# A change to a kernel

A Trainium2 kernel in raw Bass. Each change is traced through the code before it is run; then its result is given, and at the end why.

## The inputs

From the reference program:

~~~python
D_MODEL = 1024
BATCH = 1
SEQ = 1024
DEPTH = 1
DEC_BATCH = 1
DEC_SEQ = 1024
PAST_LEN = 128
MIX_W = D_MODEL
POOL_W = MIX_W // 2
N_POOL = 4
POOL_GROUP = POOL_W // N_POOL
POOL_WINDOWS = (2, 4, 8, 16)
HEAD_DIM = 64
N_HEADS = (MIX_W - POOL_W) // HEAD_DIM
N_KV = 2
GROUP = N_HEADS // N_KV
Q_W = N_HEADS * HEAD_DIM
KV_W = N_KV * HEAD_DIM
IN_W = POOL_W + Q_W + 2 * KV_W
AX_DIM = HEAD_DIM // 2
ROPE_THETA = 10000.0
GRID_W = 64
Q_BLOCK = 128
D_FF = ((8 * D_MODEL // 3 + 255) // 256) * 256
PLE_DIM = 256
EPS = 1e-6
kernel_name = "hybrid_pool_gqa_axial_encoder"
_drawn_inputs = setup_inputs
def setup_inputs(seed: int = 0) -> dict:
    key = jax.random.key(seed)
    ks = jax.random.split(key, 24)
    f32 = jnp.float32
    def nrm(k, shape, scale):
        return jax.random.normal(k, shape, f32) * scale
    def gain(k, shape):
        return 1.0 + 0.05 * jax.random.normal(k, shape, f32)
    return {
        "x_prompt": nrm(ks[0], (BATCH, SEQ, D_MODEL), 1.0),
        "x_sample": nrm(ks[1], (DEC_BATCH, DEC_SEQ, D_MODEL), 1.0),
        "p_prompt": nrm(ks[2], (DEPTH, BATCH, SEQ, PLE_DIM), 1.0),
        "p_sample": nrm(ks[3], (DEPTH, DEC_BATCH, DEC_SEQ, PLE_DIM), 1.0),
        "ln_mix_pre": gain(ks[4], (DEPTH, D_MODEL)),
        "ln_mix_post": gain(ks[5], (DEPTH, D_MODEL)),
        "w_in": nrm(ks[6], (DEPTH, D_MODEL, IN_W), D_MODEL ** -0.5),
        "pool_w": nrm(ks[7], (DEPTH, N_POOL, POOL_GROUP, POOL_GROUP), POOL_GROUP ** -0.5),
        "pool_scale": gain(ks[8], (DEPTH, POOL_W)),
        "q_norm": gain(ks[9], (DEPTH, HEAD_DIM)),
        "k_norm": gain(ks[10], (DEPTH, HEAD_DIM)),
        "w_out": nrm(ks[11], (DEPTH, MIX_W, D_MODEL), MIX_W ** -0.5),
        "ln_ffn_pre": gain(ks[12], (DEPTH, D_MODEL)),
        "ln_ffn_post": gain(ks[13], (DEPTH, D_MODEL)),
        "w_gate": nrm(ks[14], (DEPTH, D_MODEL, D_FF), D_MODEL ** -0.5),
        "w_up": nrm(ks[15], (DEPTH, D_MODEL, D_FF), D_MODEL ** -0.5),
        "w_down": nrm(ks[16], (DEPTH, D_FF, D_MODEL), D_FF ** -0.5),
        "w_ple_proj": nrm(ks[17], (DEPTH, PLE_DIM, D_MODEL), PLE_DIM ** -0.5),
        "w_ple_gate": nrm(ks[18], (DEPTH, D_MODEL, D_MODEL), D_MODEL ** -0.5),
        "b_ple_gate": nrm(ks[19], (DEPTH, D_MODEL), 0.02),
    }
def setup_inputs(seed=0):
    import zlib
    import numpy as np
    out = dict(_drawn_inputs(seed))
    spreads = {}
    factors = {'q_norm': 8.0, 'k_norm': 8.0, 'b_ple_gate': 29.053}
    for name, (base, spread) in spreads.items():
        noise = np.random.default_rng([zlib.crc32(name.encode()), seed]).standard_normal(out[name].shape)
        drawn = base * np.exp(spread * noise) if base else spread * noise
        out[name] = __import__('jax').numpy.asarray(drawn.astype(out[name].dtype))
    for name, factor in factors.items():
        out[name] = (out[name] * factor).astype(out[name].dtype)
    return out
~~~

## The kernel

This version passes the check below. Parts that the changes do not touch are left out, as marked.

~~~python
import itertools
from collections import namedtuple
from contextlib import ExitStack, contextmanager
import numpy as np
import concourse.bass as bass
from concourse import mybir
F32 = mybir.dt.float32
F32R = mybir.dt.float32r
BF16 = mybir.dt.bfloat16
ALU = mybir.AluOpType
ACT = mybir.ActivationFunctionType
AX = mybir.AxisListType
P = 128
D = 1024
SEQ = 1024
NSEQ = 2
KT = D // P
NT = SEQ // P
# ... lines 19 to 34 left out
CH = 512
NCH = NSEQ * SEQ // CH
# ... lines 37 to 42 left out
NJ = DFF // P // 2
# ... lines 44 to 52 left out
        for part in range(len(DPART)):
# ... lines 54 to 56 left out
UNITS = ffn_units()
NU = len(UNITS)
NST = NU * NP
LASTP = len(DPART) - 1
FIRST_OF = {u.fill: u.n for u in reversed(UNITS)}
NG = NJ
# ... lines 63 to 67 left out
EV_OUT = tuple(evict_counts(k) for k in range(3))
# ... lines 69 to 74 left out
def fill_pieces(f):
    nk = UNITS[FIRST_OF[f]].nk
    return [(k, min(2, nk - k)) for k in range(0, nk, 2)]
FILL_USE = {}
PIECES = 0
for _f in (0, 5):
    FILL_USE[_f] = PIECES
    PIECES += NP * len(fill_pieces(_f))
POST_SQ = PIECES
PIECES += KT
# ... lines 85 to 96 stand in the diff
    return 16 * len(range(slot, uses, 3))
class Signal:
    def __init__(self, sem, start=0):
        self.sem, self.base, self.count = sem, start, 0
    def by(self, ins, n=1):
        ins.then_inc(self.sem, n)
# ... lines 103 to 136 left out
def encoder_layer(nc, x, p, ident_d, cos_d, sin_d, edge_d, g_mix_pre, g_mix_post, w_in, pool_w,
                  pool_scale, q_norm, k_norm, w_out, g_ffn_pre, g_ffn_post, w_gate, w_up, w_down,
                  w_proj, w_pgate, b_pgate, y):
    x1t_d = nc.dram_tensor("x1_turned", (NCH, P, KT, CH), F32, kind="Internal").ap()
    h2f_d = nc.dram_tensor("h2_forms", (NSEQ, P, NP, KG, CH), F32, kind="Internal").ap()
    fff_d = nc.dram_tensor("ff_forms", (NSEQ, P, NP, NJ, 2, CH), F32, kind="Internal").ap()
    f_d = nc.dram_tensor("f_turned", (NSEQ, P, KT, SEQ), F32, kind="Internal").ap()
    x2_d = nc.dram_tensor("x2_turned", (NSEQ, P, KT, SEQ), F32, kind="Internal").ap()
    x2s_d = nc.dram_tensor("x2_split", (P, KT, 2, 2, CH), F32, kind="Internal").ap()
    e_d = nc.dram_tensor("e_turned", (NSEQ, P, KT, SEQ), F32, kind="Internal").ap()
    top = ExitStack()
    with top:
        def sem(name):
            return top.enter_context(nc.semaphore(name))
        def sb(stack, name, shape, dt=F32):
            return stack.enter_context(nc.sbuf_tensor(name, shape, dt))
        ps = top.enter_context(nc.psum_tensor("ps", [P, 8, 512], F32))
# ... lines 154 to 156 left out
        gpost2 = sb(top, "gpost2", [P, KT])
# ... lines 158 to 252 left out
        cs3 = sb(s_y, "cs3", [P, SEQ])
        sb(s_y, "gate_raw", [P, 4 * CH])
# ... lines 255 to 261 left out
        sb(s_ring, "ring_front", [P, 2 * 4 * CH])
        xr = sb(s_ring, "xr", [P, 2, SEQ])
        s_ring.close()
        ring = sb(two, "ring", [P, 3, 2, 2, CH], F32R)
        s_praw = ExitStack()
        ptok = sb(s_praw, "ptok", [P, NSEQ, NT, PLE])
        pwraw = sb(s_praw, "pwraw", [P, 2, D])
        s_praw.close()
        ev = sb(two, "ev", [P, 3, 2, CH])
# ... lines 271 to 276 stand in the diff
        s_eo = ExitStack()
        eo = sb(s_eo, "eo", [P, 2, SEQ])
        s_eo.close()
        sumsq = sb(two, "sumsq", [P, SEQ])
        s_sum = ExitStack()
        sumhl = sb(s_sum, "sumhl", [P, 2, CH], F32R)
        s_sum.close()
        rnorm = sb(two, "rnorm", [P, SEQ])
        two.close()
        def acc_tile(b):
            return racc[:, b, KG - 1] if b < NP else rest[:]
        def x2_row(s, k):
            if s == 0:
                return reg[:, k, 0:2] if k < NP else reg[:, 1, 2:4]
            return reg[:, (0, 2, 3, 4, 5, 6)[k], 2:4] if k < 6 else ring[:, k - 6]
        GSLOT = (2 * NU) % 3
# ... lines 293 to 299 stand in the diff
            "x_turned", "ht_hi", "ht_split", "kv_done", "u_done", "q_done", "v_hi", "k_raw",
            "v_split", "u_out", "q_out", "u_turned", "u_stored", "k_stack", "k_turned", "k_stored",
# ... lines 302 to 304 left out
            "xd_in0", "xd_in1", "gains_in", "a_turned", "c_hi", "c_split", "mix_c0", "mix_done",
            "m_sum", "m_root", "mix_read", "x1_ready", "x1_sum", "x1_root", "h2_ready", "x1_turned", "x1_out",
# ... lines 307 to 315 left out
            "g_hi", "g_split", "gate_done", "proj_done", "sig_done", "prod_done", "y_ready",
            "y_turned", "y_out", "y_st0", "y_st1", "x2_hi", "x2_split", "x2_free", "fb_in", "xb_in0", "xb_in1",
            "sq_done0", "fx_done",
            "pads_set")}
        later = {**{f"op_in{i}": ("strip_in" + str(i + 2), 48 if i < 3 else 32) for i in range(6)},
                 "op_in6": ("xd_in0", 16 * NT), "fhi_out0": ("xd_in1", 16 * NT),
                 "fhi_out1": ("x1_stored", 16 * NSEQ * NT), "x2_row": ("raw_in0", 176), "e_out0": ("raw_in1", 176),
# ... lines 323 to 329 stand in the diff
        def at_least(name, n):
            return on(name), later[name][1] + n
# ... lines 332 to 364 left out
        def _(sp):
# ... lines 366 to 463 left out
            def stage_in(use, src):
                if use >= 3:
                    sp.wait_ge(S["stg_free"], use - 2)
                dst = stg[:, use % 3, 0:src.shape[1] * src.shape[2]]
                sp.dma_start(dst.rearrange("p (k n) -> p k n", n=src.shape[2]), src)\
                    .then_inc(S[f"stg_in{use % 3}"], 16)
            def fill_in(f, i):
                s, part = divmod(f, 5)
                if part:
                    k0, nk = DPART0[part - 1], DPART[part - 1]
                    sp.wait_ge(S["step_done"], NP * (FIRST_OF[f] - 1) + i + 1)
                    sp.dma_start(reg[:, i, 0:nk].rearrange("p k e n -> p k (e n)").bitcast(F32),
                                 fff_d[s, :, FORM[i], k0:k0 + nk].rearrange("p k e n -> p k (e n)"))\
                        .then_inc(on(f"op_in{i}"), 16)
# ... lines 478 to 480 left out
            def forms_landed(f):
                s, part = divmod(f, 5)
                pairs = DPART0[part - 1] + DPART[part - 1]
                for k in (1, 2):
                    sp.wait_ge(S[f"ev_out{k}"], 16 * EV_OUT[k][FIRST_OF[5 * s] + pairs])
                sp.wait_ge(S["g11_out"], 16 * (NG * s + pairs))
                for k in range(3):
                    sp.wait_ge(*at_least(f"fhi_out{k}", hi_landed(k, HI_USES * (NG * s + pairs))))
            def ff_rows(u, at, forms, e):
                return fff_d[u.seq, :, at:at + forms, u.j, e, :]
            def hi_out(u, r):
                n = NG * u.seq + u.j
                slot = (HI_USES * n + r) % 3
                if r < 4:
                    sp.wait_ge(S["f_hi"], 4 * n + r + 1)
                else:
                    sp.wait_ge(S["f_lo"], 4 * n + 4)
                at, forms, e = ((0, 1, 0), (3, 2, 0), (1, 2, 0), (5, 2, 0), (5, 2, 1))[r]
                src = fhi[:, slot] if forms == 2 else fhi[:, slot, 0:1]
                sp.dma_start(ff_rows(u, at, forms, e), src.bitcast(F32)).then_inc(on(f"fhi_out{slot}"), 16)
            def lo_out(u, r):
                n = NG * u.seq + u.j
                sp.wait_ge(S["f_lo"], 4 * n + r + 1)
                if r == 0:
                    sp.dma_start(ff_rows(u, 0, 1, 1), g11[:].unsqueeze(1)).then_inc(S["g11_out"], 16)
                else:
                    sp.dma_start(ff_rows(u, (0, 3, 1)[r], 2, 1), ev[:, r]).then_inc(S[f"ev_out{r}"], 16)
            def f_out(u, tile, done, row, half):
# ... lines 509 to 543 stand in the diff
                    sp.wait_ge(S["w_split"], NP * (NU - 1))
                else:
                    sp.wait_ge(S["g_split"], m - 1)
                sp.dma_start(gate_raw(m).rearrange("p (k n) -> p k n", n=P),
                             w_pgate[:, n * P:(n + 1) * P].rearrange("(k p) n -> p k n", p=P))\
                    .then_inc(S[f"ple_in{m % 2}"], 16)
            def x2_in(k):
                if k == KT - 1:
                    sp.wait_ge(S["a_end"], NU - 1)
                    sp.wait_ge(S["step_done"], NP * (NU - 2))
                    sp.wait_ge(*at_least("x2s_out", 32 * KT))
                else:
                    sp.wait_ge(S["step_done"], NP * (NU - 1) + k + 1)
                dst = x2_row(0, k).rearrange("p t e n -> p (t e n)").bitcast(F32)
                sem = on("x2_row") if k == KT - 1 else on(f"op_in{k}")
                sp.dma_start(dst, x2s_d[:, k].rearrange("p t e n -> p (t e n)")).then_inc(sem, 16)
            def e_store(m):
                s, n = divmod(m, KT)
                sp.wait_ge(*at_least("e_done", m + 1))
                sp.dma_start(e_d[s, :, n, :], eo[:, m % 2]).then_inc(on(f"e_out{m % 2}"), 16)
            sp.wait_ge(S["x1_stored"], NSEQ * NT * 16)
            for b in range(2):
                sp.wait_ge(S[f"h2_st{b}"], 32 * NP * NSEQ)
                sp.wait_ge(S[f"xa_in{b}"], (NSEQ * (NT // 2) + 1) * 16)
# ... lines 568 to 580 left out
            for u in UNITS:
                for i in range(NP):
# ... lines 583 to 591 left out
                    if u.n and i == 1:
# ... lines 593 to 596 left out
                        elif before.part == LASTP:
                            f_out(before, 2, "d_end", KG, 0)
                    if u.down and u.part == LASTP and i == 5:
                        f_out(u, 1, "d_sum", KG, 1)
                    if u.down and u.part == LASTP and i == 6:
                        f_out(u, 2, "a_end", 0, 0)
                    if i == 1 and u.n + 1 < NU:
# ... lines 604 to 611 stand in the diff
                    if u.n == NU - 1:
                        x2_in(i - 1 if i else KT - 1)
                    for f, n in FIRST_OF.items():
# ... lines 615 to 624 left out
            def e_in(m):
                s, n = divmod(m, KT)
                if m < 2:
                    sp.wait_ge(S["step_done"], NST)
                    sp.wait_ge(*at_least(f"e_out{m}", 16 * NSEQ * KT // 2))
                else:
                    sp.wait_ge(S["prod_done"], m - 1)
                sp.dma_start(er[:, m % 2], e_d[s, :, n, :]).then_inc(on(f"er_in{m % 2}"), 16)
            def residual_in(m):
                s, n = divmod(m, KT)
# ... lines 635 to 666 stand in the diff
                sp.dma_start(y[s * NT:(s + 1) * NT, :, n * P:(n + 1) * P].rearrange("t p n -> p t n"),
                             yrow[:, m % 2]).then_inc(S[f"y_st{m % 2}"], 16)
# ... lines 669 to 693 stand in the diff
            for b in range(2):
                sp.wait_ge(S[f"y_st{b}"], 16 * KT)
            alone(sp)
        @block.gpsimd
        def _(pool):
            step = Signal(S["step_g"])
            def go(ins):
                step.by(ins)
                pool.wait_ge(step.sem, step.value)
                alone(pool)
# ... lines 704 to 788 left out
            def sums(u, which):
                n = u.n
                s0, s1 = sum_block(u, 0), sum_block(u, 1)
                if which == 0:
# ... lines 793 to 795 left out
                    ins = nc.gpsimd.tensor_tensor(s0, raw_block(u, 0, 0), raw_block(u, 1, 0), ALU.subtract)
                elif which == 1:
# ... lines 798 to 801 left out
                    ins = nc.gpsimd.tensor_tensor(s1, raw_block(u, 1, 1), s0, ALU.subtract)
                elif which == 2:
                    ins = nc.gpsimd.tensor_tensor(raw_block(u, 1, 0), raw_block(u, 1, 0), raw_block(u, 1, 1),
                                                  ALU.add)
                else:
                    pool.wait_ge(S["w_split"], NP * n + 2)
                    ins = nc.gpsimd.tensor_tensor(s1, raw_block(u, 0, 1), s1, ALU.subtract)
                ins.then_inc(S["w_sums"], 1)
            def forms_of(u, which):
                n = NG * u.seq + u.j
                if which == 0:
                    pool.wait_ge(S["ff_done"], 4 * n + 3)
                    ins = nc.gpsimd.tensor_tensor(ev[:, 1, 1], ev[:, 1, 0], ev[:, 2, 0], ALU.subtract)
                elif which == 1:
                    pool.wait_ge(S["t_done"], 4 * n + 1)
                    ins = nc.gpsimd.tensor_tensor(ev[:, 2, 0], ev[:, 2, 0], g11[:], ALU.subtract)
                elif which == 2:
                    pool.wait_ge(S["t_done"], 4 * n + 2)
                    ins = nc.gpsimd.tensor_tensor(ev[:, 2, 1], ev[:, 1, 0], ev[:, 2, 0], ALU.subtract)
                else:
                    pool.wait_ge(S["ff_done"], 4 * n + 4)
                    pool.wait_ge(S["t_done"], 4 * n + 3)
                    ins = nc.gpsimd.tensor_tensor(ev[:, 0, 1], ev[:, 0, 0], ev[:, 2, 1], ALU.subtract)
                ins.then_inc(S["t_done"], 1)
            def add_base(u, which):
                pool.wait_ge(S["b_sum"], u.n + 1)
                t = acc_tile(acc_at(u, (0, 2, 3)[which]))
                nc.gpsimd.tensor_tensor(t, t, ev[:, 0], ALU.add).then_inc(S["acc_sum"], 1)
# ... lines 830 to 833 left out
            for u in UNITS:
                nxt = UNITS[u.n + 1] if u.n + 1 < NU else None
                for i in range(NP):
# ... lines 837 to 847 left out
                    n = row_at(u, i, 2)
                    if n is not None:
                        pool.wait_ge(S["x2_scaled"], n + 1)
# ... lines 851 to 859 stand in the diff
        def _(pe):
            def mm(out, lhs, rhs, start, stop):
                return nc.tensor.matmul(out, lhs, rhs, start=start, stop=stop)
# ... lines 863 to 1087 left out
            def embed_tile(m):
# ... lines 1089 to 1091 left out
                if m == 0:
                    pe.wait_ge(*at_least("ps_split", 1))
                if n >= 2:
                    pe.wait_ge(*at_least("e_done", m - 1))
# ... lines 1096 to 1106 left out
            pe.wait_ge(*at_least("e_done", 2 * KT))
# ... lines 1108 to 1122 left out
                for t in range(NT):
                    last = turn(ps[:, 6 + t // 4, (t % 4) * P:(t % 4 + 1) * P], sig[:, m % 2, t * P:(t + 1) * P])
                last.then_inc(S["y_turned"], 1)
# ... lines 1126 to 1132 stand in the diff
            for n, done in enumerate(("a_end", "b_sum", "c_end", "d_end")):
                pe.wait_ge(S[done], NU)
            pe.wait_ge(S["g_split"], 2)
            for j, k in enumerate(ROWS0):
                if k == KT - 1:
                    pe.wait_ge(*at_least("x2_row", 16))
                else:
                    pe.wait_ge(*at_least(f"op_in{k}", 16 * (2 * len(DPART) + 1)))
# ... lines 1141 to 1143 left out
            for m in range(2, 2 * KT):
                pe.wait_ge(S["g_split"], m + 1)
                pe.wait_ge(S["sig_done"], m - 1)
                for k in range(KT):
# ... lines 1148 to 1154 stand in the diff
                turn_y(m - 1)
            turn_y(2 * KT - 1)
        @block.scalar
        def _(act):
            copy = lambda out, src, **k: nc.scalar.activation(out, src, ACT.Copy, **k)
# ... lines 1160 to 1167 left out
            def square(i, s):
                act.wait_ge(S[f"xa_in{s}"], (g * (NT // 2) + i + 1) * 16)
                nc.scalar.activation(junk_a[:], xs_a[:, s, :], ACT.Square,
                                     accum_out=small[:, s:s + 1]).then_inc(S["x_sum"], 1)
                act.wait_ge(S["x_sum"], g * NT + 2 * i + s + 1)
                root(small[:, s:s + 1], small[:, s:s + 1], D).then_inc(S["x_root"], 1)
            def turned_hi(n, s):
                act.wait_ge(S["x_turned"], n + 1)
                act.wait_ge(S["q_done"], n + 1)
                copy(ht[:, s, 0].rearrange("p k n -> p (k n)"), pair(0)).then_inc(S["ht_hi"], 1)
# ... lines 1178 to 1180 left out
            with act.Fori(0, NSEQ) as g:
                stages[act] = (g, 0)
                def strip(k):
                    src, landed = strip_place(k)
                    act.wait_ge(S[landed], strips_landed(g, k))
                    if k < KT:
                        ins = copy(win[:, 0, k, :], src, scale=gin[:, k:k + 1])
                    elif k < KT + 4:
                        ins = copy(wout_a[:, 0, k - KT, :], src)
                    else:
                        ins = copy(wout_b[:, 0, k - KT - 4, :], src)
# ... lines 1192 to 1342 left out
            def fill_hi(f, i):
# ... lines 1344 to 1346 left out
                for n, (k, size) in enumerate(fill_pieces(f)):
                    use = FILL_USE[f] + i * len(fill_pieces(f)) + n
# ... lines 1349 to 1351 left out
                    if f == 5 and k == 2:
                        act.wait_ge(S[("d_sum", "a_end", "c_end", "d_end")[i % 4]], u.n - (1 if i < 4 else 0))
                    copy(reg[:, i, k:k + size, 0, :],
                         stg[:, use % 3, 0:size * CH].rearrange("p (k n) -> p k n", n=CH)).then_inc(S["op_hi"], 1)
            def silu(u, which):
# ... lines 1357 to 1363 left out
                else:
                    act.wait_ge(S[("d_sum", "c_end", "d_end")[which - 1]], u.n + 1)
                    out = src = ev[:, (1, 2, 0)[which - 1], 0]
                nc.scalar.activation(out, src, ACT.Silu).then_inc(S["silu"], 1)
            def ff_hi(u, r):
                n = NG * u.seq + u.j
                use = HI_USES * n + r
                slot = use % 3
                act.wait_ge(*at_least(f"fhi_out{slot}", hi_landed(slot, use)))
                if use >= 3 and (use - 3) % HI_USES < 4:
                    act.wait_ge(S["f_lo"], 4 * ((use - 3) // HI_USES) + (use - 3) % HI_USES + 1)
                if r == 0:
                    act.wait_ge(S["ff_done"], 4 * n + 1)
                    copy(fhi[:, slot, 0], g11[:]).then_inc(S["f_hi"], 1)
                    return
                act.wait_ge(S["t_done"], 4 * n + (3, 3, 4)[r - 1])
                copy(fhi[:, slot].rearrange("p x n -> p (x n)"), ev[:, (1, 2, 0)[r - 1]].rearrange("p x n -> p (x n)"))\
                    .then_inc(S["f_hi"], 1)
            def middle(u):
                act.wait_ge(S["step_done"], NP * u.n + 1)
                act.wait_ge(S["d_end"], u.n)
                act.wait_ge(S["ev_out0"], 16 * EV_OUT[0][u.n])
                act.wait_ge(S["f_lo"], 4 * (NG * (u.seq + 1) if u.down else NG * u.seq + u.j))
                act.wait_ge(S["acc_sum"], POOL_ADDS[u.n])
# ... lines 1388 to 1393 stand in the diff
                    act.wait_ge(S[f"stg_in{use % 3}"], 16 * (use // 3 + 1))
                    nc.scalar.activation(stg[:, use % 3, :], stg[:, use % 3, :], ACT.Square).then_inc(S["f_sq"], 1)
# ... lines 1396 to 1406 stand in the diff
                act.wait_ge(*at_least(f"e_out{m % 2}", 16 * (m // 2)))
                copy(eo[:, m % 2], pair(4 * s + 2 * (m % 2))).then_inc(on("e_done"), 1)
            def tokens_hi(s):
                act.wait_ge(S["pp_turned"], s + 1)
                for k in range(2):
                    last = copy(pturn[:, s, 0, k], pair(4 * s + 2 * k))
                last.then_inc(S["pp_hi"], 1)
            def tile_hi(m):
                if m == 0:
                    for k in range(3):
                        act.wait_ge(*at_least(f"fhi_out{k}", hi_landed(k, HI_USES * NG * NSEQ)))
                    act.wait_ge(S["g11_out"], 16 * NG * NSEQ)
                    act.wait_ge(S["x2_out"], 16 * KT)
# ... lines 1420 to 1428 stand in the diff
            weights_hi(0)
            for st in range(-4, NST + 1):
                u, i = UNITS[min(max(st, 0) // NP, NU - 1)], st % NP
# ... lines 1432 to 1450 left out
                if inside and u.down and u.part == 0 and i == 5:
                    act.wait_ge(S["step_done"], NP * u.n + 5)
                    copy(acc_tile(acc_at(u, 1)).rearrange("p x n -> p (x n)"), pair(0)).then_inc(S["a_end"], 1)
# ... lines 1454 to 1464 left out
                if inside and u.n == NU - 1 and i in (2, 4):
                    tile_hi(i // 2 - 1)
            def y_rows(m):
                b = m % 2
                act.wait_ge(S["y_turned"], m + 1)
# ... lines 1470 to 1476 stand in the diff
                if m >= 2:
# ... lines 1478 to 1499 stand in the diff
            step = Signal(S["step_v"])
            V = nc.vector
            def go(ins):
                step.by(ins)
                dve.wait_ge(step.sem, step.value)
# ... lines 1505 to 1513 left out
            def head_sums(src, h, done):
                a = tmp_a[:, 0:h, :]
                go(V.tensor_tensor(a, src, src, ALU.mult))
                V.tensor_reduce(small[:, 6:6 + h], a, AX.X, ALU.add).then_inc(done, 1)
# ... lines 1518 to 1529 left out
            def norm(n, s):
                dve.wait_ge(S["x_root"], n + 1)
# ... lines 1532 to 1677 left out
            def fill_lo(fill, i):
                pieces = fill_pieces(fill)
                for n, (k, size) in enumerate(pieces):
                    use = FILL_USE[fill] + i * len(pieces) + n
# ... lines 1682 to 1685 left out
                    dve.sem_inc(S["stg_free"], 1)
# ... lines 1687 to 1748 left out
                V.tensor_tensor(flat(out), flat(base), pair(6), ALU.add).then_inc(S["d_end"], 1)
# ... lines 1750 to 1759 left out
            def ff_lo(u, r):
                n = NG * u.seq + u.j
                slot = (HI_USES * n + r) % 3
# ... lines 1763 to 1771 left out
                if r == 3:
                    use = HI_USES * n + 4
                    dve.wait_ge(*at_least(f"fhi_out{use % 3}", hi_landed(use % 3, use)))
                    dve.wait_ge(S["f_lo"], 4 * n + 2)
                    out = flat(fhi[:, use % 3])
                V.tensor_tensor(out, src, f(flat(fhi[:, slot])), ALU.subtract).then_inc(S["f_lo"], 1)
            def sum_halves(t, out):
                go(V.tensor_copy(out[:, 0], sumsq[:, t * CH:(t + 1) * CH]))
                V.tensor_tensor(out[:, 1], sumsq[:, t * CH:(t + 1) * CH], f(out[:, 0]), ALU.subtract)\
                    .then_inc(S["sum_split"], 1)
            def norm_step(u, i):
                r = norm_at(u, i)
                n, odd = divmod(r - SQ_AT - 2, 2)
                if 0 <= n < KT and not odd:
                    use = POST_SQ + n
                    dve.wait_ge(S["f_sq"], n + 1)
# ... lines 1788 to 1791 left out
                    dve.sem_inc(S["stg_free"], 1)
                if r in SPLIT_AT:
                    t = SPLIT_AT.index(r)
                    dve.wait_ge(S["sum_done"], t)
                    sum_halves(t, sumhl)
                if INV_AT <= r < INV_AT + 4:
                    dve.wait_ge(S["sum_root"], 1)
                    part = rnorm[:, (r - INV_AT) * 256:(r - INV_AT + 1) * 256]
                    go(V.reciprocal(part, part))
                n = row_at(u, i, 1)
                if n is not None:
                    dve.wait_ge(S["stg_in0"], 16 * (slot_uses(0, PIECES) + n + 1))
                    V.scalar_tensor_tensor(out=stg[:, 0], in0=stg[:, 0], scalar=gpost2[:, n:n + 1], in1=rnorm[:],
                                           op0=ALU.mult, op1=ALU.mult).then_inc(S["x2_scaled"], 1)
                n = row_at(u, i, 3)
                if n is not None:
                    dve.wait_ge(S["x2_hi"], n + 1)
                    V.tensor_tensor(stg[:, 1].bitcast(F32R), stg[:, 0], stg[:, 2], ALU.subtract)\
# ... lines 1810 to 1816 stand in the diff
                for k in range(2):
                    last = V.tensor_tensor(pturn[:, s, 1, k], pair(4 * s + 2 * k), f(pturn[:, s, 0, k]), ALU.subtract)
                last.then_inc(S["pp_split"], 1)
            dve.wait_ge(*at_least("ps_hi", 1))
            V.tensor_tensor(psp[:, 1], pwraw[:], f(psp[:, 0]), ALU.subtract).then_inc(on("ps_split"), 1)
            tokens_lo(0)
            weights_lo(0)
            for st in range(-4, NST + 1):
# ... lines 1825 to 1861 left out
                if inside and u.n == NU - 1 and i in (2, 4):
                    tile_lo(i // 2 - 1)
            def y_sum(m):
                t = sig[:, m % 2]
                dve.wait_ge(S["sig_done"], m + 1)
                dve.wait_ge(*at_least(f"er_in{m % 2}", 16 * (m // 2 + 1)))
                V.tensor_tensor(t, t, er[:, m % 2], ALU.mult).then_inc(S["prod_done"], 1)
# ... lines 1869 to 1910 stand in the diff
    row, col = (t // GRID_W).astype(np.float32), (t % GRID_W).astype(np.float32)
    ax = HD // 2
# ... lines 1913 to 1948 left out
~~~

## The check

Each version is built for the chip and then run in the instruction-level simulator with its race detector on. The run must end, and the outputs must be finite and agree with the reference within bounds. A version can fail by a data race, a semaphore race, a deadlock, NaN or inf, wrong values, a read of memory that it has not written, or a refusal by the build. The simulator fills memory that was never written with NaN and refuses most reads of bytes that still belong to an earlier tile.

## Change 1, to the kernel above

~~~diff
--- before.py
+++ after.py
@@ -85,12 +85,14 @@
 FILL_PIECE = {0: 0, 5: NP * len(fill_pieces(0))}
 def slot_uses(slot, uses):
     return len(range(slot, uses, 3))
-SQ_AT, SPLIT_AT, TOKENS_AT, ROOT_AT, INV_AT, ROW_AT, ROW_STEPS = 7, (24, 26), (25, 27), 28, 29, 33, 5
+SQ_AT, SPLIT_AT, TOKENS_AT, ROOT_AT, INV_AT, ROW_AT, ROW_STEPS = 7, (23, 25), (25, 27), 28, 29, 33, 5
 def norm_at(u, i):
     return NP * u.j + i if u.seq == 1 and not u.down else -1
 def row_at(u, i, phase):
     n, r = divmod(norm_at(u, i) - ROW_AT - phase, ROW_STEPS)
     return n if r == 0 and 0 <= n < KT else None
+def row_loads(slot, n):
+    return len(range(slot, KT, 6)) + n // 3 + 1
 ROWS0 = (KT - 1,) + tuple(range(KT - 1))
 HI_USES = 5
 def hi_landed(slot, uses):
@@ -271,6 +273,10 @@
         s_gsp = ExitStack()
         gsp = sb(s_gsp, "gsp", [P, 3, 2, KT * P], F32R)
         s_gsp.close()
+        s_cs4 = ExitStack()
+        sb(s_cs4, "gsp_front", [P, 2 * 2 * KT * P])
+        cs45 = sb(s_cs4, "cs45", [P, 2, SEQ])
+        s_cs4.close()
         fhi = sb(two, "fhi", [P, 3, 2, CH], F32R)
         g11 = sb(two, "g11", [P, CH])
         stg = sb(two, "stg", [P, 3, 2 * CH])
@@ -293,7 +299,9 @@
         def gate_raw(n):
             return wraw[:, GSLOT, (n % 2) * 2 * CH:(n % 2 + 1) * 2 * CH]
         def chain_slot(n):
-            return ev[:, n] if n < 3 else cs3[:].rearrange("p (t n) -> p t n", t=2)
+            return ev[:, n] if n < 3 else (cs3[:] if n == 3 else cs45[:, n - 4]).rearrange("p (t n) -> p t n", t=2)
+        def gate_slot(m):
+            return m if m < 3 else m % 2
         S = {n: sem(n) for n in (
             "first_in", "raw_in0", "raw_in1", "strip_in2", "strip_in3", "strip_in4", "strip_in5", "strip_in6",
             "strip_in7", "strip_hi", "strip_split", "xa_in0", "xa_in1", "x_sum", "x_root", "k_sums", "k_root", "q_sums", "q_root", "h_ready",
@@ -323,7 +331,9 @@
                  "e_out1": ("xa_in1", 16 * (NSEQ * (NT // 2) + 1)), "cs_in0": ("xb_in0", 0), "cs_in1": ("xb_in1", 0),
                  "cs_in2": ("first_in", 32), "cs_in3": ("pw_raw", 16), "er_in0": ("fb_in", 0),
                  "er_in1": ("x2_free", 0), "x2s_out": ("x1_sum", NSEQ * NT), "e_done": ("x1_root", NSEQ * NT),
-                 "cs_out0": ("c_hi", NSEQ * NT), "cs_out1": ("c_split", NSEQ * NT), "ps_hi": ("a_turned", NSEQ * NT),
+                 "cs_in4": ("h2_ready", NSEQ * NT), "cs_in5": ("m_sum", NSEQ * NT),
+                 "cs_out0": ("c_hi", NSEQ * NT), "cs_out1": ("c_split", NSEQ * NT), "cs_out2": ("x_root", NSEQ * NT + 1),
+                 "ps_hi": ("a_turned", NSEQ * NT),
                  "ps_split": ("mix_read", NSEQ * NT), "fhi_out2": ("xa_in0", 16 * (NSEQ * (NT // 2) + 1))}
         def on(name):
             return S[later[name][0]]
@@ -509,35 +519,6 @@
                 sp.wait_ge(S[done], u.n + 1)
                 sp.dma_start(f_d[u.seq, :, row + 2 * u.q:row + 2 * u.q + 2, half * CH:(half + 1) * CH],
                              ev[:, tile]).then_inc(S[f"ev_out{tile}"], 16)
-            def norm_in(u, i):
-                n, odd = divmod(norm_at(u, i) - SQ_AT, 2)
-                if 0 <= n < KT and not odd:
-                    if n == 0:
-                        for k in range(3):
-                            sp.wait_ge(S[f"ev_out{k}"], 16 * EV_OUT[k][FIRST_OF[5]])
-                    stage_in(POST_SQ + n, f_d[0, :, n, :].rearrange("p (t n) -> p t n", t=2))
-                n = row_at(u, i, 0)
-                if n is not None:
-                    if n:
-                        sp.wait_ge(S["x2_out"], 16 * n)
-                        sp.wait_ge(*at_least("x2s_out", 32 * n))
-                    else:
-                        sp.wait_ge(S["stg_free"], PIECES)
-                    sp.dma_start(stg[:, 0], f_d[0, :, n, :]).then_inc(S["stg_in0"], 16)
-                    sp.dma_start(stg[:, 1].rearrange("p (c n) -> p c n", c=2),
-                                 x1t_d[0:2, :, n, :].rearrange("c p n -> p c n")).then_inc(S["stg_in1"], 16)
-                n = row_at(u, i, 3)
-                if n is not None:
-                    sp.wait_ge(S["x2_sum"], n + 1)
-                    sp.dma_start(x2_d[0, :, n, :], stg[:, 0]).then_inc(S["x2_out"], 16)
-                n = row_at(u, i, 4)
-                if n is not None:
-                    sp.wait_ge(S["x2_hi"], n + 1)
-                    sp.dma_start(x2s_d[:, n, :, 0, :], stg[:, 2].rearrange("p (t n) -> p t n", t=2))\
-                        .then_inc(on("x2s_out"), 16)
-                    sp.wait_ge(S["x2_split"], n + 1)
-                    sp.dma_start(x2s_d[:, n, :, 1, :], stg[:, 1].rearrange("p (t n) -> p t n", t=2))\
-                        .then_inc(on("x2s_out"), 16)
             def gate_in(m):
                 n = m % KT
                 if m < 2:
@@ -604,8 +585,6 @@
                         weights_in(UNITS[u.n + 1], 1)
                     if i == 5 and u.n + 2 < NU:
                         weights_in(UNITS[u.n + 2], 0)
-                    if norm_at(u, i) >= 0:
-                        norm_in(u, i)
                     if u.n == NU - 2 and i == 5:
                         gate_in(0)
                         gate_in(1)
@@ -635,32 +614,8 @@
                 if m >= 2:
                     sp.wait_ge(S["y_ready"], m - 1)
                 if s:
-                    sp.wait_ge(*at_least(f"cs_out{n % 2}", 16 * (n // 2 + 1)))
+                    sp.wait_ge(*at_least(f"cs_out{n % 3}", 16 * (n // 3 + 1)))
                 sp.dma_start(xr[:, m % 2], x2_d[s, :, n, :]).then_inc(S[f"xr_in{m % 2}"], 16)
-            def square_in(n):
-                if n >= 4:
-                    sp.wait_ge(S["sq_done0"], n - 3)
-                else:
-                    for k in range(3):
-                        sp.wait_ge(S[f"ev_out{k}"], 16 * EV_OUT[k][NU])
-                    sp.wait_ge(S["d_end"], NU)
-                sp.dma_start(chain_slot(n % 4), f_d[1, :, n, :].rearrange("p (t n) -> p t n", t=2))\
-                    .then_inc(on(f"cs_in{n % 4}"), 16)
-            def row_in(n):
-                a = 2 * (n % 2)
-                if n >= 2:
-                    sp.wait_ge(*at_least(f"cs_out{n % 2}", 16 * (n // 2)))
-                    sp.wait_ge(S["x2_split"], KT + n - 1)
-                else:
-                    sp.wait_ge(S["sq_done0"], KT)
-                sp.dma_start(chain_slot(a), f_d[1, :, n, :].rearrange("p (t n) -> p t n", t=2))\
-                    .then_inc(on(f"cs_in{a}"), 16)
-                sp.dma_start(chain_slot(a + 1), x1t_d[2:4, :, n, :].rearrange("c p n -> p c n"))\
-                    .then_inc(on(f"cs_in{a + 1}"), 16)
-            def row_out(n):
-                sp.wait_ge(S["x2_sum"], KT + n + 1)
-                sp.dma_start(x2_d[1, :, n, :].rearrange("p (t n) -> p t n", t=2), chain_slot(2 * (n % 2)))\
-                    .then_inc(on(f"cs_out{n % 2}"), 16)
             def y_store(m):
                 s, n = divmod(m, KT)
                 sp.wait_ge(S["y_out"], m + 1)
@@ -669,25 +624,12 @@
             for m in range(2):
                 e_in(m)
                 residual_in(m)
-            for n in range(4):
-                square_in(n)
             for m in range(2 * KT):
                 if m + 3 < 2 * KT:
                     gate_in(m + 3)
-                if m == 0:
-                    for n in range(4, KT):
-                        square_in(n)
-                if m == 2:
-                    row_in(0)
-                    row_in(1)
                 if m and m + 1 < 2 * KT:
                     e_in(m + 1)
                     residual_in(m + 1)
-                if 4 <= m < KT:
-                    for n in (2 * (m - 4), 2 * (m - 4) + 1):
-                        row_out(n)
-                        if n + 2 < KT:
-                            row_in(n + 2)
                 if m:
                     y_store(m - 1)
             y_store(2 * KT - 1)
@@ -851,9 +793,9 @@
                         pool.wait_ge(S["stg_in1"], 16 * (slot_uses(1, PIECES) + n + 1))
                         nc.gpsimd.tensor_tensor(stg[:, 0], stg[:, 0], stg[:, 1], ALU.add).then_inc(S["x2_sum"], 1)
             for n in range(KT):
-                a = 2 * (n % 2)
+                a = 2 * (n % 3)
                 pool.wait_ge(S["x2_scaled"], KT + n + 1)
-                pool.wait_ge(*at_least(f"cs_in{a + 1}", 16 * (2 + n // 2 + 1)))
+                pool.wait_ge(*at_least(f"cs_in{a + 1}", 16 * row_loads(a + 1, n)))
                 nc.gpsimd.tensor_tensor(chain_slot(a), chain_slot(a), chain_slot(a + 1), ALU.add)\
                     .then_inc(S["x2_sum"], 1)
         @block.tensor
@@ -1126,7 +1068,7 @@
             def gate_row(m, k, first, last):
                 for t in range(2):
                     for r, (a, e) in enumerate(((0, 0), (0, 1), (1, 0))):
-                        done = mm(ps[:, 2 * (m % 2) + t, :], gsp[:, m % 3, a, k * P:(k + 1) * P],
+                        done = mm(ps[:, 2 * (m % 2) + t, :], gsp[:, gate_slot(m), a, k * P:(k + 1) * P],
                                   x2_row(m // KT, k)[:, t, e], first and r == 0, last and r == 2)
                 if last:
                     done.then_inc(S["gate_done"], 1)
@@ -1148,7 +1090,7 @@
                     if m == KT:
                         pe.wait_ge(S["x2_split"], KT + k + 1)
                     gate_row(m, k, k == 0, k == KT - 1)
-                if m == 2:
+                if m == 3:
                     for t in range(2):
                         pe.wait_ge(S["sum_split"], 3 + t)
                         token_sums(t, sumhl, 4 + t)
@@ -1388,6 +1330,14 @@
                 copy(ev[:, 0].rearrange("p x n -> p (x n)"), pair(0)).then_inc(S["a_mid"], 1)
             def norm_step(u, i):
                 r = norm_at(u, i)
+                n, odd = divmod(r - SQ_AT, 2)
+                if 0 <= n < KT and not odd:
+                    use = POST_SQ + n
+                    act.wait_ge(S["stg_free"], use - 2)
+                    if n == 0:
+                        for k in range(3):
+                            act.wait_ge(S[f"ev_out{k}"], 16 * EV_OUT[k][FIRST_OF[5]])
+                    act.dma_start(stg[:, use % 3], f_d[0, :, n, :]).then_inc(S[f"stg_in{use % 3}"], 16)
                 n, odd = divmod(r - SQ_AT - 1, 2)
                 if 0 <= n < KT and not odd:
                     use = POST_SQ + n
@@ -1396,11 +1346,30 @@
                 if r == ROOT_AT:
                     act.wait_ge(S["sum_done"], 2)
                     root(rnorm[:], pair(2), D).then_inc(S["sum_root"], 1)
+                n = row_at(u, i, 4)
+                if n is not None:
+                    act.wait_ge(S["x2_hi"], n + 1)
+                    act.dma_start(x2s_d[:, n, :, 0, :], stg[:, 2].rearrange("p (t n) -> p t n", t=2))\
+                        .then_inc(on("x2s_out"), 16)
+                    act.wait_ge(S["x2_split"], n + 1)
+                    act.dma_start(x2s_d[:, n, :, 1, :], stg[:, 1].rearrange("p (t n) -> p t n", t=2))\
+                        .then_inc(on("x2s_out"), 16)
+                n = row_at(u, i, 0)
+                if n is not None:
+                    if n:
+                        act.wait_ge(S["x2_out"], 16 * n)
+                        act.wait_ge(*at_least("x2s_out", 32 * n))
+                    else:
+                        act.wait_ge(S["stg_free"], PIECES)
+                    act.dma_start(stg[:, 0], f_d[0, :, n, :]).then_inc(S["stg_in0"], 16)
+                    act.dma_start(stg[:, 1].rearrange("p (c n) -> p c n", c=2),
+                                  x1t_d[0:2, :, n, :].rearrange("c p n -> p c n")).then_inc(S["stg_in1"], 16)
                 n = row_at(u, i, 3)
                 if n is not None:
                     act.wait_ge(S["x2_sum"], n + 1)
                     act.wait_ge(*at_least("x2s_out", 32 * n))
                     copy(stg[:, 2].bitcast(F32R), stg[:, 0]).then_inc(S["x2_hi"], 1)
+                    act.dma_start(x2_d[0, :, n, :], stg[:, 0]).then_inc(S["x2_out"], 16)
             def e_tile(m):
                 s = m // KT
                 act.wait_ge(S["proj_done"], m + 1)
@@ -1420,9 +1389,11 @@
                     act.wait_ge(*at_least("x2s_out", 32 * KT))
                     act.wait_ge(S["f_lo"], 4 * NG * NSEQ)
                 act.wait_ge(S[f"ple_in{m % 2}"], 16 * (m // 2 + 1))
+                if m == 2:
+                    act.wait_ge(S["sq_done0"], 6)
                 if m >= 3:
-                    act.wait_ge(S["gate_done"], m - 2)
-                copy(gsp[:, m % 3, 0], gate_raw(m)).then_inc(S["g_hi"], 1)
+                    act.wait_ge(S["gate_done"], m - 1)
+                copy(gsp[:, gate_slot(m), 0], gate_raw(m)).then_inc(S["g_hi"], 1)
             act.wait_ge(S["p_in"], 16 * (1 + NSEQ))
             copy(psp[:, 0], pwraw[:]).then_inc(on("ps_hi"), 1)
             tokens_hi(0)
@@ -1470,7 +1441,46 @@
                 if m >= 2:
                     act.wait_ge(S[f"y_st{b}"], 16 * (m // 2))
                 copy(yrow[:, b].rearrange("p t n -> p (t n)"), pair(6)).then_inc(S["y_out"], 1)
-            tile_hi(2)
+            def square_in(n):
+                if n < 6:
+                    for k in range(3):
+                        act.wait_ge(S[f"ev_out{k}"], 16 * EV_OUT[k][NU])
+                    act.wait_ge(S["d_end"], NU)
+                    act.wait_ge(S["f_lo"], 4 * NG * NSEQ)
+                else:
+                    act.wait_ge(S["sq_done0"], n - 5)
+                act.dma_start(chain_slot(n % 6), f_d[1, :, n, :].rearrange("p (t n) -> p t n", t=2))\
+                    .then_inc(on(f"cs_in{n % 6}"), 16)
+            def square(n):
+                act.wait_ge(*at_least(f"cs_in{n % 6}", 16 * (n // 6 + 1)))
+                t = chain_slot(n % 6)
+                nc.scalar.activation(t, t, ACT.Square).then_inc(S["f_sq"], 1)
+            def row_in(n):
+                a = 2 * (n % 3)
+                if n >= 3:
+                    act.wait_ge(*at_least(f"cs_out{n % 3}", 16 * (n // 3)))
+                    act.wait_ge(S["x2_split"], KT + n - 2)
+                else:
+                    act.wait_ge(S["sq_done0"], KT)
+                act.dma_start(chain_slot(a), f_d[1, :, n, :].rearrange("p (t n) -> p t n", t=2))\
+                    .then_inc(on(f"cs_in{a}"), 16)
+                act.dma_start(chain_slot(a + 1), x1t_d[2:4, :, n, :].rearrange("c p n -> p c n"))\
+                    .then_inc(on(f"cs_in{a + 1}"), 16)
+            def row_hi(n):
+                act.wait_ge(S["x2_sum"], KT + n + 1)
+                act.dma_start(x2_d[1, :, n, :].rearrange("p (t n) -> p t n", t=2), chain_slot(2 * (n % 3)))\
+                    .then_inc(on(f"cs_out{n % 3}"), 16)
+                copy(x2_row(1, n)[:, :, 0], chain_slot(2 * (n % 3))).then_inc(S["x2_hi"], 1)
+            for n in range(4):
+                square_in(n)
+            for n in range(4):
+                square(n)
+            square_in(6)
+            square_in(7)
+            square_in(4)
+            square_in(5)
+            for n in range(4, KT):
+                square(n)
             for m in range(2 * KT):
                 n = m % KT
                 act.wait_ge(S["gate_done"], m + 1)
@@ -1478,22 +1488,26 @@
                     act.wait_ge(S["y_turned"], m - 1)
                 nc.scalar.activation(sig[:, m % 2], pair(2 * (m % 2)), ACT.Sigmoid,
                                      bias=bgate[:, n:n + 1]).then_inc(S["sig_done"], 1)
-                if m + 3 < 2 * KT:
-                    tile_hi(m + 3)
-                if m < 2:
-                    for k in range(4 * m, 4 * m + 4):
-                        act.wait_ge(*at_least(f"cs_in{k % 4}", 16 * (m + 1)))
-                        t = chain_slot(k % 4)
-                        nc.scalar.activation(t, t, ACT.Square).then_inc(S["f_sq"], 1)
+                if m == 0:
+                    tile_hi(2)
+                elif m + 2 < 2 * KT:
+                    tile_hi(m + 2)
                 if m == 2:
+                    row_in(0)
+                    row_in(1)
+                if m == 3:
                     act.wait_ge(S["sum_done"], 4)
                     root(rnorm[:], pair(4), D).then_inc(S["sum_root"], 1)
+                    row_in(2)
+                if 4 <= m < KT:
+                    for k in (2 * m - 7, 2 * m - 6):
+                        if 3 <= k < KT:
+                            row_in(k)
                 if m:
                     y_rows(m - 1)
                 if 4 <= m < KT:
                     for k in (2 * (m - 4), 2 * (m - 4) + 1):
-                        act.wait_ge(S["x2_sum"], KT + k + 1)
-                        copy(x2_row(1, k)[:, :, 0], chain_slot(2 * (k % 2))).then_inc(S["x2_hi"], 1)
+                        row_hi(k)
             y_rows(2 * KT - 1)
         @block.vector
         def _(dve):
@@ -1810,7 +1824,7 @@
                         .then_inc(S["x2_split"], 1)
             def tile_lo(m):
                 dve.wait_ge(S["g_hi"], m + 1)
-                V.tensor_tensor(gsp[:, m % 3, 1], gate_raw(m), f(gsp[:, m % 3, 0]), ALU.subtract)\
+                V.tensor_tensor(gsp[:, gate_slot(m), 1], gate_raw(m), f(gsp[:, gate_slot(m), 0]), ALU.subtract)\
                     .then_inc(S["g_split"], 1)
             def tokens_lo(s):
                 dve.wait_ge(S["pp_hi"], s + 1)
@@ -1869,42 +1883,41 @@
                 dve.wait_ge(S["prod_done"], m + 1)
                 dve.wait_ge(S[f"xr_in{m % 2}"], 16 * (m // 2 + 1))
                 V.tensor_tensor(t, t, xr[:, m % 2], ALU.add).then_inc(S["y_ready"], 1)
-            tile_lo(2)
+            both = lambda t: t[:].rearrange("p (t n) -> p t n", t=2)
+            for k in range(KT):
+                t = chain_slot(k % 6)
+                dve.wait_ge(S["f_sq"], KT + k + 1)
+                if k == 0:
+                    ins = V.tensor_copy(both(sumsq), t)
+                else:
+                    dve.wait_ge(S["sq_done0"], k)
+                    ins = V.tensor_tensor(both(sumsq), both(sumsq), t, ALU.add)
+                ins.then_inc(S["sq_done0"], 1)
             for m in range(2 * KT):
+                if m == 0:
+                    tile_lo(2)
+                elif m + 2 < 2 * KT:
+                    tile_lo(m + 2)
                 y_sum(m)
-                if m + 3 < 2 * KT:
-                    tile_lo(m + 3)
-                if m < 2:
-                    for k in range(4 * m, 4 * m + 4):
-                        t = chain_slot(k % 4)
-                        both = sumsq[:].rearrange("p (t n) -> p t n", t=2)
-                        dve.wait_ge(S["f_sq"], KT + k + 1)
-                        if k == 0:
-                            ins = V.tensor_copy(both, t)
-                        else:
-                            dve.wait_ge(S["sq_done0"], k)
-                            ins = V.tensor_tensor(both, both, t, ALU.add)
-                        ins.then_inc(S["sq_done0"], 1)
-                    if m == 1:
-                        dve.wait_ge(S["sq_done0"], KT)
-                        for t in range(2):
-                            dve.wait_ge(S["sum_done"], 2 + t)
-                            sum_halves(t, sumhl)
-                if m in (2, 3):
+                if m == 0:
+                    dve.wait_ge(S["sq_done0"], KT)
+                    sum_halves(0, sumhl)
+                if m == 3:
+                    dve.wait_ge(S["sum_done"], 3)
+                    sum_halves(1, sumhl)
+                if m == 4:
                     dve.wait_ge(S["sum_root"], 2)
-                    part = rnorm[:, (m - 2) * CH:(m - 1) * CH]
-                    go(V.reciprocal(part, part))
+                    go(V.reciprocal(rnorm[:], rnorm[:]))
                 if 4 <= m < KT:
                     for k in (2 * (m - 4), 2 * (m - 4) + 1):
-                        a = 2 * (k % 2)
+                        a = 2 * (k % 3)
                         t = chain_slot(a)
-                        dve.wait_ge(*at_least(f"cs_in{a}", 16 * (2 + k // 2 + 1)))
-                        V.scalar_tensor_tensor(out=t, in0=t, scalar=gpost2[:, k:k + 1],
-                                               in1=rnorm[:].rearrange("p (t n) -> p t n", t=2),
+                        dve.wait_ge(*at_least(f"cs_in{a}", 16 * row_loads(a, k)))
+                        V.scalar_tensor_tensor(out=t, in0=t, scalar=gpost2[:, k:k + 1], in1=both(rnorm),
                                                op0=ALU.mult, op1=ALU.mult).then_inc(S["x2_scaled"], 1)
                     for k in (2 * (m - 4), 2 * (m - 4) + 1):
                         dve.wait_ge(S["x2_hi"], KT + k + 1)
-                        V.tensor_tensor(x2_row(1, k)[:, :, 1], chain_slot(2 * (k % 2)), f(x2_row(1, k)[:, :, 0]),
+                        V.tensor_tensor(x2_row(1, k)[:, :, 1], chain_slot(2 * (k % 3)), f(x2_row(1, k)[:, :, 0]),
                                         ALU.subtract).then_inc(S["x2_split"], 1)
 def rope_tables():
     t = np.arange(SEQ)
~~~

### Trace

1. Hunks in order.
- Constants: `SPLIT_AT` moves from (24, 26) to (23, 25); `row_loads` is new.
- Allocation: `cs45` lies behind `gsp_front` on the `gsp` base.
- `chain_slot` grows from 4 to 6 slots; `gate_slot(m)` replaces `m % 3`.
- `later`: `cs_in4` on `h2_ready`, `cs_in5` on `m_sum`, `cs_out2` on `x_root`.
- SP: `norm_in`, `square_in`, `row_in`, `row_out` leave; `residual_in` uses `cs_out{n%3}`.
- Pool: `a = 2 * (n % 3)` and `row_loads`.
- PE: `gate_slot`; the sequence-1 sums move from m=2 to m=3, banks 4 and 5.
- ACT: takes over those DMAs; `tile_hi` waits change; squares move before the gate loop.
- DVE: squares are added before the loop; split and reciprocal are moved.

2. Space and overlay. `gsp` is 3*2*1024 = 6144 words per partition. `gsp_front` is 4096 words and `cs45` 2048, so the new stack has the same extent and `cs45` is exactly `gsp` slot 2. On the same base, `fhi` takes words 0–3071, `g11` 3072–3583 and `stg` 3584–6655. So `cs45` overlays parts of all three `stg` slots. No growth.

3. Is `stg` dead when `square_in(4)` lands? ACT ran `tile_hi(0)` first, with `x2_out` at 16*KT and `x2s_out` at 32*KT. These are the last readers of `stg` by DMA, and they follow `x2_sum`, `x2_hi` and `x2_split` of row 7. Gate tiles 0 and 1 stay inside words 0–4095. Closed by `tile_hi(0)`.

4. Does gate tile 2 collide with squares 4 and 5? `tile_hi(2)` has `act.wait_ge(S["sq_done0"], 6)`; DVE increments in order k=0..7, so 6 means k=4 and 5 were read. Later `row_in(2)` overwrites `gsp` slot 2 at ACT m=3, after `gate_done` 4, so gate tile 2 has been read. Tile 3 goes to slot 1 and waits `gate_done` 2 (tile 1 read). Tile 4 goes to slot 0 and waits 3. Tile m needs gate m-2, count m-1, which is the new wait.

5. Landing counts. Squares load slots 0 and 1 twice (0,6 and 1,7) and slots 2–5 once. `square(6)` waits 16*2, `square(4)` 16*1. Row 0: slot 0, 2+0+1 = 3. Row 2: slot 4, 1+0+1 = 2. Row 7: slot 2 holds rows 1, 4, 7, so 1+3 = 4, and `row_loads(2, 7)` = 1+2+1 = 4. Each reload of a slot follows a consumer's wait on the previous load: `sq_done0` n-5 for squares 6 and 7, `sq_done0` KT for rows 0–2, and `x2_split` KT+n-2 with `cs_out` 16*(n//3) for rows 3–7. No two of these loads on one semaphore are in flight.

6. Prelude cycle? ACT loads and squares 0..3; `square_in(6)` needs `sq_done0` 1, `square_in(7)` needs 2. DVE sits in its own prelude and needs only `f_sq` KT+1 and KT+2, already given. Loads 4 and 5 follow, then squares 4..7. `sumsq` updates wait `sq_done0` k, so the same-engine read-after-write carries a semaphore. DVE's adds need no gate result.

7. Removed wait: the old `square_in` stood behind `e_in`, with `step_done` NST. `cs3` could cover weight space still read by PE. The new code waits for all three `ev_out` at `EV_OUT[k][NU]`, `d_end` NU and `f_lo`. The stored outputs of the last unit include every product, the last step's among them, so matmul reads are complete. The overlay of `cs3` is in left-out lines; `ev` itself is guarded by the same `ev_out` waits.

8. Removed wait: `residual_in(0)` reads `x2_d[0]`, and SP now waits on `x2_out` nowhere printed. Is the store ordered? `tile_hi(0)` waits `x2_out` 128, then `g_hi` 1, then `tile_lo(0)` gives `g_split` 1. `gate_in(2)` takes the `else` branch, `sp.wait_ge(S["g_split"], m - 1)` = 1. The SP loop issues only gates 3 and up, `tile_hi(2)` needs a second load on `ple_in0`, and the printed tail starts at `e_in(0)`. So `gate_in(2)` precedes it in the left-out lines, and that chain orders the read. `x2_in(7)` keeps its own `x2s_out` 256 wait and comes first at i=0.

9. Fill-phase DMAs on ACT. Square load n at r=7+2n waits `stg_free` POST_SQ+n-2; piece n-3 is freed at r=9+2(n-3), before. Row n: load r=33+5n, phase 3 at 36+5n, phase 4 at 37+5n. The `x2_d` store follows the `x2_sum` wait. The `x2s_d` stores wait `x2_hi` and `x2_split`, the latter given by DVE at 36+5n. The next load at 38+5n waits for both stores. The last phase is r=72, below 77. SP and ACT issue on different queues, but increments to `stg_in` are separated by `stg_free`.

10. `SPLIT_AT` 23: the add of n=7 falls at r=9+14=23, the same DVE step, before the split in program order. The Trainium skill's Vector page says program order alone does not make such a read safe. The add is in left-out lines, followed by `dve.sem_inc(S["stg_free"], 1)`, a sequencer increment that signals the slot free; that fits an add issued through `go`, which waits, though the line is unseen. At r=25 DVE waits `sum_done` 1, which PE produces at `TOKENS_AT` 25 from a split made at 23. PE would have to need later DVE work of step 25 for a cycle; weight splits run ahead (`weights_lo(0)`, st from -4). The exact PE line is left out.

11. Sequence-1 sums. `sumhl` shares bytes with `rnorm`; DVE's first use is after its own rows, and `sum_root` 1 was waited earlier, so PE's old reads are over. DVE m=0 gives `sum_split` 3. PE m=3 finishes gate 3, sums half 0, giving `sum_done` 3, and waits `sum_split` 4. DVE m=3 needs `tile_lo(5)` and `y_sum(3)`. ACT m=3 runs the sigmoid and `tile_hi(5)` (`gate_done` 4, given before the sums) and only then waits `sum_done` 4. `er` and `xr` loads 3 are issued at SP m=2. No cycle. Root reads banks 4 and 5; gates use 0–3 and turns 6–7.

12. Gate loop. m=0: ACT sigmoid, `tile_hi(2)`; DVE `tile_lo(2)`, `y_sum(0)`; PE m=2 needs `g_split` 3 and `sig_done` 1. m=1: tile 3 was loaded at SP m=0 with `g_split` 2. Middle, m=5: ACT issues rows 3 and 4, needing rows 0 and 1 split by DVE m=4 and stored at ACT m=4. m=6: rows 5 and 6 need rows 2 and 3, done at m=5. m=7: row 7 needs row 4 from m=6. `residual_in(8)` at SP m=7 waits `cs_out0` 16, stored at m=4; row 7 waits `cs_out1` 48.

13. Semaphore bases: `h2_ready` 16 and `m_sum` 16 match the one-per-tile pattern of `x1_sum` and `c_hi`. `x_root` uses 17. The printed `square` gives one root per tile; an extra prefetch exists on `xa_in0` and `xa_in1` (the +1 in their totals), so one extra root is plausible, but its issue lines are left out. If the real total were 16, `cs_out2` waits would hang; nothing printed shows that.

14. Names and legality: ACT may issue HWDGE copies with no cast; `square` is redefined only after its old calls were traced. The `cs45` rearranges keep shape [P, 2, 512].

15. Forecast: every printed wait closes. The riskiest access is `square_in(4)` and gate tile 2 over the same bytes, closed by `sq_done0` 6 and by `tile_hi(0)`'s store waits. Residual doubt lies in the `x_root` base and the unseen lines around r=23 and r=25. The version should pass.

Verdict before the run: it passes the check (chance of passing: 80 in 100).

### Result

The version passed the check. It also gave the right result on a Trainium2 chip.

## Why change 1 passed

A near version failed with a data race:

~~~text
RaceCondition: Single-core race (core 0)
WRITE(gsp) without proper synchronization with prior op READ(cs45) which is DVE instruction #1731, but this WRITE is only synchronized with DVE instructions through #1728.
Prior Instruction I-21601 : DVE TensorTensor wait:S[sq_done0]>=4 out=[dt.float32@sumsq_set:[[1024, 128], [1, 1024]]] in=[dt.float32@sumsq_set:[[1024, 128], [1, 1024]], dt.float32@cs45_set:[[2048, 128], [1, 1024]]] op=AluOpType.add  update:S[sq_done0]++1
[cut]
~~~

From that version to this one:

~~~diff
--- before.py
+++ after.py
@@ -1390,4 +1390,6 @@
                     act.wait_ge(S["f_lo"], 4 * NG * NSEQ)
                 act.wait_ge(S[f"ple_in{m % 2}"], 16 * (m // 2 + 1))
+                if m == 2:
+                    act.wait_ge(S["sq_done0"], 6)
                 if m >= 3:
                     act.wait_ge(S["gate_done"], m - 1)
~~~

The tightest spot is `gsp` slot 2. It covers words 4096 to 6143 of its allocation, the same bytes as `cs45`, which holds chain slots 4 and 5 with squares 4 and 5. ACT's `tile_hi(2)` writes the first half, which is chain slot 4. DVE's `tile_lo(2)` later writes the second half, which is chain slot 5.

In `tile_hi`, ACT waits for `gate_done` only when `m >= 3`, so nothing there holds tile 2. In the near version, ACT's last printed wait on DVE's adds before that copy is `square_in(7)` with `sq_done0` 2, the add of k=1. The message fits: the write is ordered through DVE #1728, while the `cs45` read is #1731, three later, and carries `wait:S[sq_done0]>=4`. That is the add of k=4. The writer is not named by instruction; it is likely the `copy` of `tile_hi(2)`.

The line `act.wait_ge(S["sq_done0"], 6)` is met only after the adds of k=4 and k=5, so both squares have been read. DVE's write follows through `g_hi`. The rule comes from the message: a write needs synchronisation with another engine's earlier reads of the same bytes, whatever tensor name they use.

The trace in hindsight. The forecast was right. Step 4 decided it, with the overlay worked out in step 2.

Step 4 says "Tile m needs gate m-2"; for m=4 that is false, since slot 0 last held tile 0 and tile 2 sat in slot 2, so `gate_done` 3 is stricter than needed.

Step 12 says "row 7 waits `cs_out1` 48"; the value is 16*(7//3) = 32, from the stores of rows 1 and 4. The 48 belongs to `residual_in(15)`.

Steps 7, 8, 10 and 13 leaned on left-out lines: the overlay of `cs3`, the place of `gate_in(2)`, the add at r=23 and the `x_root` total. The pass in the simulator shows no fault there in its run, and a base of 17 that was too high would have hung `row_in(5)`. The chip run adds a right result only.

To carry over. When a buffer slot is overlaid with scratch under another name, check that the slot's first writer waits for the last reader of the scratch on the other engine, especially where the usual reuse wait starts only at a later index.
